# A change to a kernel

A Trainium2 kernel in raw Bass. Each change is traced through the code before it is run; then its result is given, and at the end why.

## The inputs

From the reference program:

~~~python
D_MODEL = 1024
BATCH = 1
SEQ = 256
DEPTH = 1
D_MIX = D_MODEL
ATTN_WIDTH = D_MIX // 2
N_DIFF_HEADS = 4
DIFF_HEAD_DIM = ATTN_WIDTH // (2 * N_DIFF_HEADS)
DIFF_V_DIM = 2 * DIFF_HEAD_DIM
ATTN_QK = N_DIFF_HEADS * 2 * DIFF_HEAD_DIM
POOL_WIDTH = D_MIX - ATTN_WIDTH
POOL_WINDOWS = (2, 4, 8, 16)
N_POOL_GROUPS = len(POOL_WINDOWS)
POOL_GROUP_DIM = POOL_WIDTH // N_POOL_GROUPS
D_IN_PROJ = 2 * ATTN_QK + ATTN_WIDTH + POOL_WIDTH
ROPE_THETA = 500000.0
ROPE_DIM = DIFF_HEAD_DIM // 4
Q_BLOCK = 128
N_EXPERTS = 32
TOP_K = 4
D_EXPERT = D_MODEL
SWIGLU_LIMIT = 7.0
SWIGLU_ALPHA = 1.702
MOE_BLOCK = 128
PLE_DIM = 256
EPS = 1e-6
N_Q_HEADS = 8
N_KV_HEADS = 2
GROUP = N_Q_HEADS // N_KV_HEADS
HEAD_DIM = 64
ROT_DIM = HEAD_DIM // 4
WINDOW = 128
ATTN_BLOCK = 128
ATTN_WIDTH_2 = N_Q_HEADS * HEAD_DIM
KV_WIDTH = N_KV_HEADS * HEAD_DIM
HGRN_HEADS = 4
HGRN_KEY_DIM = 128
HGRN_VAL_DIM = 128
HGRN_KEY_WIDTH = HGRN_HEADS * HGRN_KEY_DIM
HGRN_WIDTH = HGRN_HEADS * HGRN_VAL_DIM
def setup_inputs(seed=0):
    out = dict(first_inputs(seed))
    for name, value in second_inputs(seed + 1).items():
        if name != "x":
            out[name + "_2"] = value
    return out
def setup_inputs(seed=0):
    import zlib
    import numpy as np
    out = dict(_drawn_inputs(seed))
    spreads = {}
    factors = {'lam_k2': 5.372,
     'b_gate': 3.732,
     'b_up': 8.0,
     'b_down': 6.212,
     'ple_gate_norm': 6.747,
     'ple_post_norm': 5.24,
     'norm1_w_2': 4.134,
     'q_norm_w_2': 8.0,
     'k_norm_w_2': 7.299,
     'attn_sinks_2': 200.0,
     'hgrn_lower_bounds_2': 2.836,
     'hgrn_norm_w_2': 20.326,
     'b_router_group_2': 64.0,
     'b_router_expert_2': 64.0,
     'norm2_w_2': 8.0,
     'w_router_group_2': 3.638,
     'w_router_expert_2': 3.527,
     'w_gate_experts_2': 3.305,
     'w_up_experts_2': 3.115,
     'w_down_experts_2': 3.111}
    for name, (base, spread) in spreads.items():
        noise = np.random.default_rng([zlib.crc32(name.encode()), seed]).standard_normal(out[name].shape)
        drawn = base * np.exp(spread * noise) if base else spread * noise
        out[name] = __import__('jax').numpy.asarray(drawn.astype(out[name].dtype))
    for name, factor in factors.items():
        out[name] = (out[name] * factor).astype(out[name].dtype)
    return out
~~~

## The kernel

This version passes the check below. Parts that the changes do not touch are left out, as marked.

~~~python
import math
from contextlib import ExitStack
import numpy as np
import concourse.bass as bass
from concourse import mybir
from concourse.bass import ds
F32 = mybir.dt.float32
I32 = mybir.dt.int32
ALU = mybir.AluOpType
ACT = mybir.ActivationFunctionType
X = mybir.AxisListType.X
P = 128
T = 256
TT = T // P
D = 1024
DC = D // P
EPS = 1e-6
# ... lines 18 to 23 left out
SLOTS = 6
SLOT = 4096
ROPE_THETA = 500000.0
ROT = 16
# ... lines 28 to 35 stand in the diff
    def sem(name):
        if name not in sems:
            sems[name] = ctx.enter_context(nc.semaphore(name))
        return sems[name]
    def sb(name, shape, dt=F32):
        return ctx.enter_context(nc.sbuf_tensor(name, shape, dt))
    with ctx:
        ring = sb("ring", [P, SLOTS, SLOT])
        h = sb("h", [P, TT, D])
        xs = sb("xs", [P, TT, D])
        xT = sb("xT", [P, DC, T])
        Z = sb("Z", [P, TT, 4864])
        scr = sb("scr", [P, 9216])
        ps = ctx.enter_context(nc.psum_tensor("ps", [P, 8, 512], F32))
        ident = sb("ident", [P, P])
# ... lines 51 to 60 left out
        gcol = sb("gcol", [P, 5, DC])
# ... lines 62 to 66 left out
        trig = sb("trig", [P, 2, 4, 8])
        qkw = sb("qkw", [P, 2, 64])
        qkw2 = sb("qkw2", [P, 2, 64])
        lams = sb("lams", [P, 4, 64])
        subln = sb("subln", [P, P])
        brt = sb("brt", [P, E])
        brt2 = sb("brt2", [P, 36])
        sinks = sb("sinks", [P, 8])
        lbc = sb("lbc", [P, 2, 4])
        lb = sb("lb", [P, 3, 4])
        hnorm = sb("hnorm", [P, P])
        st = sb("st", [P, 160])
        lst = sb("lst", [1, 48], I32)
        def bank(k):
            return ps[:, k, :]
        ss, ms, rt, rstd = (st[:, 2 * k:2 * k + 2] for k in range(4))
# ... lines 83 to 88 stand in the diff
        wT = scr[:, 6144:7680].rearrange("p (g q) -> p g q", q=P)
        poolT = scr[:, 7680:8704].rearrange("p (g t) -> p g t", t=T)
        poolM = Z[:, 0, 2048:4096].rearrange("p (s g t) -> p s g t", s=2, g=4)
        wpool = Z[:, 1, 2048:2560].rearrange("p (g d) -> p g d", g=4)
        pscale = Z[:, 1, 2560:3072]
        post = Z[:, 1, 3840:4864]
# ... lines 95 to 109 left out
        y = moe[:, 2920:3432]
        pick_bias = moe[:, 3432:3432 + CAP]
        gates_T = moe[0:E, 3496:3496 + T]
        rows = (scr[:, 1024:1536], moe[:, 3432:3688])
# ... lines 114 to 120 stand in the diff
        middle = [(cols("w_ple_proj", 0, 1024), 4), (cols("w_ple_gate", 0, 512), 6), (cols("w_ple_gate", 512, 512), 8),
                  (cols(W2, 0, 512), 10), (cols(W2, 512, 256), 12), (cols(W2, 768, 512), 14),
                  (cols(W2, 1280, 512), 16), (cols(W2, 1792, 512), 18), (cols(W2, 2304, 512), 20),
                  (cols(W2, 2816, 512), 22), (cols(W2, 3328, 512), 24), (cols(W2, 3840, 512), 26),
# ... lines 125 to 130 left out
        HC = (4, 2)
# ... lines 132 to 137 left out
        def expert_loads(k, e, s0):
            def src(name, text, **sizes):
# ... lines 140 to 205 left out
            at += n
        full = [sem(f"slot_full{s}") for s in range(SLOTS)]
        free = [sem(f"slot_free{s}") for s in range(SLOTS)]
        block = ctx.enter_context(nc.Block())
# ... lines 210 to 220 stand in the diff
                        first(s)
                        sp.dma_start(dst, src).then_inc(full[s], 16)
                with sp.Fori(1, E // PAIR[k]) as n:
                    for u in range(PAIR[k]):
                        for s, dst, src in expert_loads(k, n * PAIR[k] + u, PER[k] * u):
                            sp.wait_ge(free[s], n + FREE0[k][s])
                            sp.dma_start(dst, src).then_inc(full[s], 16)
                sp.wait_ge(sem("list"), k + 1)
                n = sp.value_load(lst[0:1, 0:1], min_val=0, max_val=NLIST)
                with sp.If(n > 0):
                    with sp.Fori(0, n) as i:
                        e = sp.value_load(lst[0:1, ds(i + 1, 1)], min_val=0, max_val=E - 1)
                        seen = [0] * SLOTS
                        for s, dst, src in expert_loads(k, e, 0):
                            if not seen[s]:
                                sp.wait_ge(free[s], E // PAIR[k] + FREE0[k][s])
                                sp.wait_ge(sem(f"over_free{k}_{s}"), i)
                            seen[s] = 1
                            sp.dma_start(dst, src).then_inc(sem(f"over_full{k}_{s}"), 16)
                    sp.wait_ge(sem(f"over_free{k}_{PER[k] - 1}"), n)
                    sp.sem_inc(sem("over_left"), 1)
            experts(0, lambda s: sp.wait_ge(sem("proj"), 2 * s + 2) if s < 4 else sp.wait_ge(sem("out1"), 2 * s - 6))
            for i, ((src, c, n), _) in enumerate(middle):
                s = i % SLOTS
                if i < SLOTS:
                    sp.wait_ge(free[s], E)
                else:
                    sp.wait_ge(sem("dense2"), middle[i - SLOTS][1])
                sp.dma_start(slot(s, c, n), src).then_inc(full[s], 16)
            last_use = [max(x[1] for x in middle[s::SLOTS]) for s in range(SLOTS)]
            experts(1, lambda s: sp.wait_ge(sem("dense2"), last_use[s]))
            for a in range(TT):
                sp.wait_ge(sem("moe_out"), TT + a + 1)
                sp.dma_start(out[0, a * P:(a + 1) * P, :], h[:, a, :]).then_inc(sem("stored"), 16)
            sp.wait_ge(sem("stored"), 16 * TT)
        @block.gpsimd
        def _(pool):
            done = [0]
            def step(ins):
                ins.then_inc(sem("pool_chain"), 1)
                done[0] += 1
                pool.wait_ge(sem("pool_chain"), done[0])
# ... lines 263 to 266 left out
            pool.affine_select(out=ident[:, :], in_=ident[:, :], compare_op=ALU.not_equal, fill=1.0, base=0,
                               pattern=[[-1, P]], channel_multiplier=1).then_inc(sem("ident"), 1)
# ... lines 269 to 298 left out
            pool.wait_ge(sem("ident"), 1)
# ... lines 300 to 305 left out
            pool.wait_ge(sem("mix_ready"), 4)
            for dst, src in ((wrt[:, :, 0:E], w["w_router"][0].rearrange("(p c) e -> p c e", p=P)),
# ... lines 308 to 312 left out
                pool.dma_start(dst, src).then_inc(sem("router_loaded"), 16)
# ... lines 314 to 322 left out
            for dst, src in ((wrt[:, :, 0:4], w["w_router_group_2"][0].rearrange("(p c) e -> p c e", p=P)),
                             (wrt[:, :, 4:36], w["w_router_expert_2"][0].rearrange("(p c) e -> p c e", p=P))):
                pool.dma_start(dst, src).then_inc(sem("router_loaded"), 16)
        @block.scalar
        def _(act):
            def load(dst, src, name="small_loaded"):
                act.dma_start(dst, src, allow_slow_non_contiguous=src.shape[-1] * src.ap[-1][0] != src.shape[-1]).then_inc(sem(name), 16)
            def norm(k, ready):
                for a in range(TT):
                    ready(a)
                    act.activation(xs[:, a, :], h[:, a, :], ACT.Square,
# ... lines 334 to 340 stand in the diff
            def small(dst, src):
                n_small[0] += 1
# ... lines 343 to 395 stand in the diff
                    act.wait_ge(sem("group_max"), 1)
                    for a in range(TT):
                        act.activation(few[:, 100 + 4 * a:104 + 4 * a], logit[:, a, 0:4], ACT.Exp, bias=few[:, 8 + a:9 + a],
                                       accum_out=few[:, 12 + a:13 + a]).then_inc(sem("group_exp"), 1)
# ... lines 400 to 403 left out
                if k == 0:
                    act.wait_ge(sem("gates_turned"), 1)
                    act.copy(gates_T, bank(7)[0:E, 0:T]).then_inc(sem("gates_copied"), 1)
                def sigmoid(q, p, n, s0):
                    if k == 0:
                        after(act, k, q, "dve", "gate_min", p)
                        act.activation(act_t, act_g, ACT.Sigmoid, scale=1.702).then_inc(done_by(q, "act", "sigmoid"), 1)
# ... lines 411 to 413 left out
                def leave_back(q, p):
                    after(act, k, q, "pe", "back", p)
                    act.copy(back, bank(7)[:, 0:T]).then_inc(done_by(q, "act", "back"), 1)
                def leave_hid(q, p):
                    after(act, k, q, "pe", "hid", p)
                    lo, n = ((T, T), (0, P))[k]
                    act.copy(hid[:, lo:lo + n], bank(7)[:, T:T + n]).then_inc(done_by(q, "act", "hid"), 1)
                def leave_y(q, p, n, s0):
                    stage(act, k, q, n, s0, "down")
                    act.copy(y[:, 0:(512, 256)[k]], bank((7, 5)[k])[:, 0:(512, 256)[k]]).then_inc(done_by(q, "act", "y"), 1)
                def leave_rows(q, p):
                    after(act, k, q, "pe", "gathered", p)
                    act.copy(rows[k], bank(6)[:, 0:(512, 256)[k]]).then_inc(done_by(q, "act", "rows"), 1)
# ... lines 427 to 459 left out
            experts(0, lambda a: act.wait_ge(sem("residual"), 3 + a))
# ... lines 461 to 467 left out
            act.wait_ge(sem("mean_sq"), EMB_NTH)
            act.activation(rt, ms, ACT.Sqrt).then_inc(sem("root"), 1)
# ... lines 470 to 474 left out
            def leave(i):
# ... lines 476 to 486 left out
                elif i < 12:
                    lo = 768 + 512 * ((i - 8) // 2)
                    ins = act.copy(Z[:, a, lo:lo + 512], b)
                else:
                    lo = 1792 + 512 * ((i - 12) // 2)
# ... lines 492 to 495 left out
            act.wait_ge(sem("mean_sq"), QK2_NTH)
            act.activation(qrt[:, 0:20], qms[:, 0:20], ACT.Sqrt).then_inc(sem("root"), 1)
# ... lines 498 to 508 left out
            for a, sc in enumerate((sA0, sA1)):
                act.wait_ge(sem("row_max"), 3 + a)
                for g in range(8):
                    act.activation(sc[:, g, :], sc[:, g, :], ACT.Exp, bias=qss[:, 8 * a + g:8 * a + g + 1],
                                   accum_out=qms[:, 8 * a + g:8 * a + g + 1]).then_inc(sem("probs"), 1)
            act.activation(qrt[:, 0:16], qrt[:, 0:16], ACT.Exp).then_inc(sem("sink_exp"), 1)
# ... lines 515 to 519 left out
            for a in range(TT):
                act.wait_ge(sem("hgrn_o"), a + 1)
                act.activation(o2_sq[:, 512 * a:512 * (a + 1)], bank(6 + a), ACT.Square).then_inc(sem("o_squares"), 1)
            act.wait_ge(sem("mean_sq"), HG_NTH)
            act.activation(qrt[:, 0:8], qms[:, 0:8], ACT.Sqrt).then_inc(sem("root"), 1)
            for b in (1, 3):
                act.wait_ge(sem("mix_turned"), 4 + b + 1)
                act.copy(xT[:, 4:8, (b // 2) * P:(b // 2 + 1) * P],
                         bank(b).rearrange("p (g t) -> p g t", g=4)).then_inc(sem("mix_copied_act"), 1)
            experts(1, lambda a: act.wait_ge(sem("residual"), 7 + a))
        @block.vector
        def _(dve):
            done = [0]
            def step(ins):
                ins.then_inc(sem("dve_chain"), 1)
                done[0] += 1
                dve.wait_ge(sem("dve_chain"), done[0])
            tt, ts, stt = dve.tensor_tensor, dve.tensor_scalar, dve.scalar_tensor_tensor
            def norm(k):
                dve.wait_ge(sem("norm_sumsq"), 2 * (k + 1))
                ts(ms, ss, 1.0 / D, EPS, ALU.mult, ALU.add).then_inc(sem("mean_sq"), 1)
                dve.wait_ge(sem("root"), NORM_NTH[k])
                step(dve.reciprocal(rstd, rt))
                for a in range(TT):
                    ts(xs[:, a, :], h[:, a, :], rstd[:, a:a + 1], None, ALU.mult).then_inc(sem("norm_xs"), 1)
                for b in range(4):
                    a, half = b // 2, b % 2
                    dve.wait_ge(sem("norm_turned"), 4 * k + b + 1)
                    tt(xT[:, 4 * half:4 * half + 4, a * P:(a + 1) * P], bank(b).rearrange("p (c t) -> p c t", c=4),
                       gcol[:, k, 4 * half:4 * half + 4, None].broadcast_to([P, 4, P]), ALU.mult)\
                        .then_inc(sem("norm_xT"), 1)
            def head_rms(src, ngroup, width, junk, nth):
                step(tt(junk, src, src, ALU.mult))
                step(dve.tensor_reduce(qss[:, 0:ngroup], junk, X, ALU.add))
                ts(qms[:, 0:ngroup], qss[:, 0:ngroup], 1.0 / width, EPS, ALU.mult, ALU.add).then_inc(sem("mean_sq"), 1)
                dve.wait_ge(sem("root"), nth)
                step(dve.reciprocal(qrs[:, 0:ngroup], qrt[:, 0:ngroup]))
            def rope(view, which, ngroup):
                half = ROT // 2
                sin, cos = (trig[:, f, 2 * which:2 * which + 2, None, :].broadcast_to([P, TT, ngroup, half])
                            for f in range(2))
                t1, t2 = view[:, :, :, 0:half], view[:, :, :, half:ROT]
                r = [tmp[:, 256 * k:256 * k + TT * ngroup * half].rearrange("p (a g k) -> p a g k", a=TT, g=ngroup)
                     for k in range(4)]
                for k, (x, y) in enumerate(((t1, cos), (t2, sin), (t2, cos), (t1, sin))):
# ... lines 565 to 572 stand in the diff
            step(tt(ang[:, :, :], posf[:, :, None].broadcast_to([P, 4, 8]),
                    freq[:, None, :].broadcast_to([P, 4, 8]), ALU.mult))
            turns = tmp[:, 0:64].rearrange("p (f s k) -> p f s k", f=2, s=4)
            big = float(1.5 * 2 ** 23)
# ... lines 577 to 585 left out
            for c in (c1, c2, c3):
                step(stt(out=red[:, :, :, :], in0=turns, scalar=-c, in1=red[:, :, :, :], op0=ALU.mult, op1=ALU.add))
            step(ts(red[:, 1], red[:, 1], math.pi / 2, None, ALU.add))
# ... lines 589 to 633 stand in the diff
            ts(qss[:, 8:16], qrs[:, 8:16], -1.0, None, ALU.mult).then_inc(sem("row_max"), 1)
# ... lines 635 to 640 stand in the diff
                step(ts(qrs[:, 8 * a + 4:8 * a + 8], qrs[:, 8 * a + 4:8 * a + 8], lam[:, 4:5], None, ALU.mult))
                step(tt(sc, sc, qrs[:, 8 * a:8 * a + 8, None].broadcast_to([P, 8, keys]), ALU.mult))
# ... lines 643 to 667 stand in the diff
                dve.wait_ge(sem("logits"), k + 1)
                dve.wait_ge(sem("router_loaded"), 16 * (6, 8)[k])
                step(tt(logit[:, :, 0:NR[k]], bank(4)[:, 0:TT * NR[k]].rearrange("p (a e) -> p a e", a=TT),
                        (brt, brt2)[k][:, None, 0:NR[k]].broadcast_to([P, TT, NR[k]]), ALU.add))
                lg = logit[:, :, off:off + E]
                if k == 1:
# ... lines 674 to 685 left out
                    ts(few[:, 8:10], few[:, 4:6], -1.0, None, ALU.mult).then_inc(sem("group_max"), 1)
# ... lines 687 to 696 left out
                ts(few[:, 0:TT], top[:, :, 0], -1.0, None, ALU.mult).then_inc(sem("top"), 1)
# ... lines 698 to 833 left out
            ts(ms, ss, 1.0 / D, EPS, ALU.mult, ALU.add).then_inc(sem("mean_sq"), 1)
            dve.wait_ge(sem("root"), EMB_NTH)
# ... lines 836 to 856 left out
            ts(qms[:, 0:20], qss[:, 0:20], 1.0 / 64, EPS, ALU.mult, ALU.add).then_inc(sem("mean_sq"), 1)
            dve.wait_ge(sem("root"), QK2_NTH)
# ... lines 859 to 865 left out
                dve.wait_ge(sem("qk_turned"), 4 + k + 1)
# ... lines 867 to 886 left out
            for k in range(4):
                kv, half = k % 2, k // 2
# ... lines 889 to 899 left out
                ts(qss[:, 8 * a:8 * a + 8], m, -1.0, None, ALU.mult).then_inc(sem("row_max"), 1)
# ... lines 901 to 950 left out
            for a in range(TT):
                dve.wait_ge(sem("pv"), 2 + a + 1)
                tt(ao[:, a, :].rearrange("p (g d) -> p g d", d=64), bank(6 + a).rearrange("p (g d) -> p g d", d=64),
                   qrs[:, 8 * a:8 * a + 8, None].broadcast_to([P, 8, 64]), ALU.mult).then_inc(sem("branch_ready"), 1)
            level(6)
            for a in range(TT):
                dve.wait_ge(sem("branch_turned"), a + 1)
                dve.tensor_copy(Z[:, a, 0:512], bank(4 + a)).then_inc(sem("branch_copied"), 1)
# ... lines 959 to 965 left out
            ts(qms[:, 0:8], qss[:, 0:8], 1.0 / P, EPS, ALU.mult, ALU.add).then_inc(sem("mean_sq"), 1)
            dve.wait_ge(sem("root"), HG_NTH)
            step(dve.reciprocal(qrs[:, 0:8], qrt[:, 0:8]))
            step(tt(o, po, qrs[:, 0:8, None].broadcast_to([P, 8, P]), ALU.mult))
            for a in range(TT):
                v = o2[:, 512 * a:512 * (a + 1)]
                tt(v, v, Z[:, a, 1280:1792], ALU.mult).then_inc(sem("branch_ready"), 1)
            for b in range(4):
# ... lines 974 to 976 left out
                tt(xs[:, a, r], bank(b), Z[:, a, 1792 + 512 * n:2304 + 512 * n], ALU.mult).then_inc(sem("branch_a"), 1)
            for a in range(TT):
                dve.wait_ge(sem("branch_turned"), a + 3)
                dve.tensor_copy(Z[:, a, 768:1280], bank(4 + a)).then_inc(sem("branch_copied"), 1)
            dve.wait_ge(sem("branch_a"), 4)
            for b in range(4):
# ... lines 983 to 987 left out
                tt(xs[:, a, r], xs[:, a, r], t, ALU.add).then_inc(sem("mixed"), 1)
            for b in (0, 2):
                dve.wait_ge(sem("mix_turned"), 4 + b + 1)
                dve.tensor_copy(xT[:, 0:4, (b // 2) * P:(b // 2 + 1) * P],
                                bank(b).rearrange("p (g t) -> p g t", g=4)).then_inc(sem("mix_copied_dve"), 1)
            for b in range(4):
# ... lines 994 to 996 left out
                tt(v, bank(4 + b), v, ALU.add).then_inc(sem("residual"), 1)
            experts(1)
        @block.tensor
        def _(pe):
            def turn(dst, src, c, stride, n, who):
                for i in range(n):
                    last = pe.transpose(dst[:, i * P:(i + 1) * P], src[:, c + i:c + i + stride * (P - 1) + 1:stride], ident[:, :])
                last.then_inc(sem(who), 1)
            def norm(k):
                for b in range(4):
                    if b % 2 == 0:
# ... lines 1008 to 1046 stand in the diff
                    last = pe.matmul(bank(4 + c)[:, i * P:(i + 1) * P], qkT[r, i, 0:P], qkT[r, 4 + i, 0:P],
                                     start=True, stop=True)
# ... lines 1049 to 1089 stand in the diff
                pe.wait_ge(sem("router_loaded"), 16 * (6, 8)[k])
                for a in range(TT):
                    for c in range(DC):
                        last = pe.matmul(bank(4)[:, NR[k] * a:NR[k] * (a + 1)], xT[:, c, a * P:(a + 1) * P],
                                         wrt[:, c, 0:NR[k]], start=c == 0, stop=c == DC - 1)
                last.then_inc(sem("logits"), 1)
                pe.wait_ge(sem("norm_xT"), 4 * (F_NORM, N2_NORM)[k] + 4)
# ... lines 1097 to 1163 left out
                def hid_turn(q, p):
                    after(pe, k, q, "dve", "hidden", p)
                    for c in range(HC[0] if k == 0 else 0):
                        dst = bank(5)[:, c * P:(c + 1) * P] if c < HC[k] - 2 else bank(7)[:, T + c % 2 * P:T + (c % 2 + 1) * P]
# ... lines 1168 to 1291 left out
            pe.wait_ge(sem("norm_xT"), 4 * G_NORM + 4)
# ... lines 1293 to 1304 left out
            for b in range(4):
# ... lines 1306 to 1308 left out
                dense(bank(4 + b), tile(a), lambda c: v[:, c, :], DC).then_inc(sem("dense2"), 1)
            norm(N1_NORM)
            pe.wait_ge(sem("norm_xT"), 4 * N1_NORM + 4)
            def project(i):
# ... lines 1313 to 1319 left out
                if i in (4, 5, 6, 7):
                    for x in range(2):
                        lo = (2 * a + x) * P
                        last = dense(bank(i % 2)[:, x * T:(x + 1) * T], lambda c: v[:, c, lo:lo + P],
                                     lambda c: xT[:, c, :], DC)
                else:
                    last = dense(bank(i % 2)[:, 0:n], tile(a), lambda c: v[:, c, :], DC)
# ... lines 1327 to 1333 stand in the diff
                last.then_inc(sem("qk_turned"), 1)
            for a in range(TT):
                last = pe.transpose(bank(6)[:, a * P:(a + 1) * P], Z[:, a, 512:640], ident[:, :])
            last.then_inc(sem("qk_turned"), 1)
# ... lines 1338 to 1383 left out
            def turn_p(ks):
                for k in ks:
# ... lines 1386 to 1392 left out
                    for i in range(4):
                        src = sA0[:, g0 + i, :] if k < 2 else sA1[:, g0 + i, (k // 2 - 1) * P:(k // 2) * P]
# ... lines 1395 to 1452 left out
            for b in range(4):
                a, n = b // 2, b % 2
                dense(bank((6, 7, 4, 5)[b]), lambda c: Z[:, a, 768 + c * P:768 + (c + 1) * P],
                      lambda c: v_h[:, c, 512 * n:512 * (n + 1)], 4).then_inc(sem("dense2"), 1)
# ... lines 1457 to 1471 stand in the diff
         "norm1_w_2", "w_in_2", "q_norm_w_2", "k_norm_w_2", "attn_sinks_2", "hgrn_lower_bounds_2", "hgrn_norm_w_2",
         "w_branch_attn_2", "w_branch_hgrn_2", "w_out_2", "norm2_w_2", "w_router_group_2", "b_router_group_2",
         "w_router_expert_2", "b_router_expert_2", "w_gate_experts_2", "w_up_experts_2", "w_down_experts_2"]
def kernel(**inputs):
# ... lines 1476 to 1487 left out
~~~

## The check

Each version is built for the chip and then run in the instruction-level simulator with its race detector on. The run must end, and the outputs must be finite and agree with the reference within bounds. A version can fail by a data race, a semaphore race, a deadlock, NaN or inf, wrong values, a read of memory that it has not written, or a refusal by the build. The simulator fills memory that was never written with NaN and refuses most reads of bytes that still belong to an earlier tile.

## Change 1, to the kernel above

~~~diff
--- before.py
+++ after.py
@@ -28,8 +28,9 @@
 LEVELS = 7
 LAMBDA_INIT = 0.8 - 0.6 * math.exp(-0.3 * 0)
 A_NORM, F_NORM, G_NORM, N1_NORM, N2_NORM = range(5)
-NORM_NTH = (1, 4, 5, 7, 10)
-QK_NTH, SUB_NTH, EMB_NTH, QK2_NTH, HG_NTH = 2, 3, 6, 8, 9
+NORM_NTH = (1, 5, 6, 8, 11)
+QK_NTH, SUB_NTH, EMB_NTH, QK2_NTH, HG_NTH = (2, 3), 4, 7, 9, 10
+Q, K, U, V = range(4)
 def two_blocks(nc, w, out):
     ctx = ExitStack()
     sems = {}
@@ -83,6 +84,7 @@
         qss, qms, qrt, qrs = (st[:, 8 + 32 * k:40 + 32 * k] for k in range(4))
         lam = st[:, 136:144]
         qkT = scr[:, 0:2048].rearrange("p (g t) -> p g t", t=T)
+        sq = scr[:, 0:2048].rearrange("p (a n) -> p a n", a=TT)
         sc1 = scr[:, 2048:4096].rearrange("p (g k) -> p g k", k=T)
         sc0 = scr[:, 4096:5120].rearrange("p (g k) -> p g k", k=P)
         tmp = scr[:, 5120:6144]
@@ -114,7 +116,10 @@
         def cols(name, lo, n):
             src = w[name][0].rearrange("(p c) n -> p c n", p=P)
             return src[:, :, lo:lo + n], src.shape[1], n
-        front = [cols("w_in", 512 * k, 512) for k in range(4)] + [cols("w_out", 512 * k, 512) for k in range(2)]
+        PARTS = (K, Q, U, V)
+        PART_LO = {Q: 0, K: 512, V: 1024, U: 1536}
+        front = [cols("w_in", PART_LO[part], 512) for part in PARTS]
+        front += [(w["w_out"][0].rearrange("(c p) n -> p c n", p=P)[:, :, 512 * k:512 * (k + 1)], DC, 512) for k in range(2)]
         def slot(s, c, n):
             return ring[:, s, 0:c * n].rearrange("p (c n) -> p c n", c=c)
         W2 = "w_in_2"
@@ -210,11 +215,27 @@
         @block.sync
         def _(sp):
             for a in range(TT):
-                sp.dma_start(h[:, a, :], w["x"][0, a * P:(a + 1) * P, :]).then_inc(sem("x_loaded"), 16)
-            for k, name in enumerate(("attn_norm", "ffn_norm", "ple_gate_norm", "norm1_w_2", "norm2_w_2")):
-                sp.dma_start(gcol[:, k, :], w[name][0].rearrange("(p c) -> p c", p=P)).then_inc(sem("gains_loaded"), 16)
+                sp.dma_start(h[:, a, :], w["x"][0, a * P:(a + 1) * P, :]).then_inc(sem(f"x_loaded{a}"), 16)
+            sp.dma_start(gcol[:, A_NORM, :], w["attn_norm"][0].rearrange("(p c) -> p c", p=P)).then_inc(sem("gain_loaded"), 16)
             for s, (src, c, n) in enumerate(front):
                 sp.dma_start(slot(s, c, n), src).then_inc(full[s], 16)
+            n_late = [0]
+            def late(dst, src):
+                n_late[0] += 1
+                sp.dma_start(dst, src, allow_slow_non_contiguous=src.shape[-1] * src.ap[-1][0] != src.shape[-1])\
+                    .then_inc(sem("late_loaded"), 16)
+            for k, name in enumerate(("ffn_norm", "ple_gate_norm", "norm1_w_2", "norm2_w_2")):
+                late(gcol[:, k + 1, :], w[name][0].rearrange("(p c) -> p c", p=P))
+            for k, name in enumerate(("q_norm_w_2", "k_norm_w_2")):
+                late(qkw2[:, k, :], w[name][0].partition_broadcast(P))
+            late(brt[:, :], w["b_router"][0].partition_broadcast(P))
+            late(brt2[:, 0:4], w["b_router_group_2"][0].partition_broadcast(P))
+            late(brt2[:, 4:36], w["b_router_expert_2"][0].partition_broadcast(P))
+            late(post, w["ple_post_norm"][0].partition_broadcast(P))
+            late(sinks[:, :], w["attn_sinks_2"][0].partition_broadcast(P))
+            late(lbc[:, :, :], w["hgrn_lower_bounds_2"].rearrange("l (h p) -> p l h", p=P))
+            late(hnorm[:, :], w["hgrn_norm_w_2"][0].partition_broadcast(P))
+            assert n_late[0] == N_LATE
             def experts(k, first):
                 for u in range(PAIR[k]):
                     for s, dst, src in expert_loads(k, u, PER[k] * u):
@@ -334,7 +355,7 @@
                                    accum_out=ss[:, a:a + 1]).then_inc(sem("norm_sumsq"), 1)
                 act.wait_ge(sem("mean_sq"), NORM_NTH[k])
                 act.activation(rt, ms, ACT.Sqrt).then_inc(sem("root"), 1)
-            norm(A_NORM, lambda a: act.wait_ge(sem("x_loaded"), 16 * TT))
+            norm(A_NORM, lambda a: act.wait_ge(sem(f"x_loaded{a}"), 16))
             for k, name in enumerate(("positions", "positions_2")):
                 load(posi[:, 2 * k:2 * k + 2], w[name][0].rearrange("(a p) -> p a", p=P), "pos_loaded")
             n_small = [0]
@@ -343,53 +364,62 @@
                 load(dst, src)
             for k, name in enumerate(("q_norm", "k_norm")):
                 small(qkw[:, k, :], w[name][0].partition_broadcast(P))
-                small(qkw2[:, k, :], w[name + "_w_2"][0].partition_broadcast(P))
             for k, name in enumerate(("lam_q1", "lam_k1", "lam_q2", "lam_k2")):
                 small(lams[:, k, :], w[name][0].partition_broadcast(P))
             small(subln[:, :], w["subln"][0].partition_broadcast(P))
             small(pscale, w["pool_scale"][0].partition_broadcast(P))
             small(wpool, w["w_pool"][0].rearrange("g c d -> c g d"))
-            small(brt[:, :], w["b_router"][0].partition_broadcast(P))
-            small(brt2[:, 0:4], w["b_router_group_2"][0].partition_broadcast(P))
-            small(brt2[:, 4:36], w["b_router_expert_2"][0].partition_broadcast(P))
-            small(post, w["ple_post_norm"][0].partition_broadcast(P))
-            small(sinks[:, :], w["attn_sinks_2"][0].partition_broadcast(P))
-            small(lbc[:, :, :], w["hgrn_lower_bounds_2"].rearrange("l (h p) -> p l h", p=P))
-            small(hnorm[:, :], w["hgrn_norm_w_2"][0].partition_broadcast(P))
             assert n_small[0] == N_SMALL
+            def leave_z(j):
+                part, a = PARTS[j // 2], j % 2
+                act.wait_ge(sem("proj"), j + 1)
+                act.wait_ge(sem("rstd"), 1)
+                if part in (Q, K):
+                    act.activation(sq[:, a, 512 * part:512 * (part + 1)], bank(j % 2), ACT.Square, scale=rstd[:, a:a + 1])\
+                        .then_inc(sem("squares"), 1)
+                lo = PART_LO[part]
+                act.activation(Z[:, a, lo:lo + 512], bank(j % 2), ACT.Identity, scale=rstd[:, a:a + 1]).then_inc(sem("z_copied"), 1)
+            for j in range(2):
+                leave_z(j)
+            act.wait_ge(sem("mean_sq"), QK_NTH[0])
+            act.activation(qrt[:, 16:32], qms[:, 16:32], ACT.Sqrt).then_inc(sem("root"), 1)
             act.wait_ge(sem("angles"), 1)
             act.activation(trig[:, :, :, :], red[:, :, :, :], ACT.Sin).then_inc(sem("trig"), 1)
-            for j in range(8):
-                act.wait_ge(sem("proj"), j + 1)
-                act.copy(Z[:, j % 2, (j // 2) * 512:(j // 2 + 1) * 512], bank((4 + j) % 8)).then_inc(sem("z_copied"), 1)
-                if j == 5:
-                    act.wait_ge(sem("mean_sq"), QK_NTH)
-                    act.activation(qrt, qms, ACT.Sqrt).then_inc(sem("root"), 1)
+            for j in range(2, 4):
+                leave_z(j)
+            act.wait_ge(sem("mean_sq"), QK_NTH[1])
+            act.activation(qrt[:, 0:16], qms[:, 0:16], ACT.Sqrt).then_inc(sem("root"), 1)
+            for j in range(4, 6):
+                leave_z(j)
+            for a in range(TT):
+                act.wait_ge(sem("qk_turned"), 2 * a + 1)
+                act.copy(qkT[:, 0:4, a * P:(a + 1) * P],
+                         bank(4 + 2 * a).rearrange("p (g t) -> p g t", g=4)).then_inc(sem("q_copied"), 1)
             act.wait_ge(sem("pooled"), 1)
             for g in range(2):
-                act.copy(poolT[:, 2 * g:2 * g + 2, :], bank(4 + g).rearrange("p (g t) -> p g t", g=2)).then_inc(sem("pool_copied"), 1)
-            for a in range(TT):
-                act.wait_ge(sem("qk_turned"), 2 * a + 1)
-                act.copy(qkT[:, 0:4, a * P:(a + 1) * P],
-                         bank((6, 0)[a]).rearrange("p (g t) -> p g t", g=4)).then_inc(sem("q_copied"), 1)
+                act.copy(poolT[:, 2 * g:2 * g + 2, :], bank(2 + g).rearrange("p (g t) -> p g t", g=2)).then_inc(sem("pool_copied"), 1)
             act.wait_ge(sem("lam_sums"), 1)
             act.activation(lam[:, 2:4], lam[:, 0:2], ACT.Exp).then_inc(sem("lam_exp"), 1)
             act.wait_ge(sem("row_max"), 1)
             for g in range(8):
                 act.activation(sc0[:, g, :], sc0[:, g, :], ACT.Exp, bias=qss[:, g:g + 1],
                                accum_out=qms[:, g:g + 1]).then_inc(sem("probs"), 1)
+            leave_z(6)
             act.wait_ge(sem("row_max"), 2)
             for g in range(8):
                 act.activation(sc1[:, g, :], sc1[:, g, :], ACT.Exp, bias=qss[:, 8 + g:9 + g],
                                accum_out=qms[:, 8 + g:9 + g]).then_inc(sem("probs"), 1)
+            leave_z(7)
+            for a in range(TT):
+                act.wait_ge(sem("mix_turned"), a + 1)
+                act.copy(xT[:, 4:8, a * P:(a + 1) * P],
+                         bank(2 + a).rearrange("p (g t) -> p g t", g=4)).then_inc(sem("mix_copied_act"), 1)
             act.wait_ge(sem("w_turned"), 2)
-            act.copy(wT[:, 4:8, :], bank(5).rearrange("p (g q) -> p g q", g=4)).then_inc(sem("w_copied_act"), 1)
+            act.copy(wT[:, 4:8, :], bank(7).rearrange("p (g q) -> p g q", g=4)).then_inc(sem("w_copied_act"), 1)
             act.wait_ge(sem("mean_sq"), SUB_NTH)
             act.activation(qrt[:, 0:8], qms[:, 0:8], ACT.Sqrt).then_inc(sem("root"), 1)
-            for b in (1, 3):
-                act.wait_ge(sem("mix_turned"), b + 1)
-                act.copy(xT[:, 4:8, (b // 2) * P:(b // 2 + 1) * P],
-                         bank(1 + b).rearrange("p (g t) -> p g t", g=4)).then_inc(sem("mix_copied_act"), 1)
+            act.wait_ge(sem("mix_turned"), TT + 2)
+            act.copy(xT[:, 0:4, P:2 * P], bank(7).rearrange("p (g t) -> p g t", g=4)).then_inc(sem("mix_copied_act"), 1)
             def experts(k, ready):
                 norm((F_NORM, N2_NORM)[k], ready)
                 if k == 1:
@@ -565,8 +595,17 @@
                     step(tt(r[k], x, y, ALU.mult))
                 step(tt(t1, r[0], r[1], ALU.subtract))
                 tt(t2, r[2], r[3], ALU.add).then_inc(sem("roped"), 1)
-            dve.wait_ge(sem("gains_loaded"), 16 * 5)
-            norm(A_NORM)
+            dve.wait_ge(sem("gain_loaded"), 16)
+            for b in range(4):
+                a, half = b // 2, b % 2
+                dve.wait_ge(sem("norm_turned"), b + 1)
+                tt(xT[:, 4 * half:4 * half + 4, a * P:(a + 1) * P], bank(4 + b).rearrange("p (c t) -> p c t", c=4),
+                   gcol[:, A_NORM, 4 * half:4 * half + 4, None].broadcast_to([P, 4, P]), ALU.mult)\
+                    .then_inc(sem("norm_xT"), 1)
+            dve.wait_ge(sem("norm_sumsq"), 2)
+            ts(ms, ss, 1.0 / D, EPS, ALU.mult, ALU.add).then_inc(sem("mean_sq"), 1)
+            dve.wait_ge(sem("root"), NORM_NTH[A_NORM])
+            dve.reciprocal(rstd, rt).then_inc(sem("rstd"), 1)
             dve.wait_ge(sem("consts"), 1)
             dve.wait_ge(sem("pos_loaded"), 32)
             step(dve.tensor_copy(posf[:, :], posi[:, :]))
@@ -589,45 +628,41 @@
             pi = 3.1415925
             ts(red[:, :, :, :], red[:, :, :, :], pi, -pi, ALU.min, ALU.max).then_inc(sem("angles"), 1)
             dve.wait_ge(sem("small_loaded"), 16 * N_SMALL)
+            heads = Z[:, :, 0:1024].rearrange("p a (k g d) -> p a k g d", k=2, d=64)
+            sums_qk, means_qk, inv_qk = (v.rearrange("p (k a g) -> p k a g", k=2, a=TT) for v in (qss, qms, qrs))
+            for nth, part in zip(QK_NTH, (K, Q)):
+                dve.wait_ge(sem("squares"), 2 * (nth - 1))
+                step(dve.tensor_reduce(sums_qk[:, part], sq[:, :, 512 * part:512 * (part + 1)].rearrange("p a (g d) -> p a g d", d=64), X, ALU.add))
+                ts(means_qk[:, part], sums_qk[:, part], 1.0 / 64, EPS, ALU.mult, ALU.add).then_inc(sem("mean_sq"), 1)
+                dve.wait_ge(sem("root"), nth)
+                step(dve.reciprocal(qrs[:, 16 * part:16 * part + 16], qrt[:, 16 * part:16 * part + 16]))
+                dve.wait_ge(sem("z_copied"), 2 * (nth - 1))
+                v = heads[:, :, part]
+                step(tt(v, v, inv_qk[:, part, :, :, None].broadcast_to([P, TT, 8, 64]), ALU.mult))
+                step(tt(v, v, qkw[:, part, None, None, :].broadcast_to([P, TT, 8, 64]), ALU.mult))
+                if part == K:
+                    dve.wait_ge(sem("trig"), 1)
+                rope(v, 0, 8)
             for k in range(2):
                 step(tt(lams[:, 2 * k, :], lams[:, 2 * k, :], lams[:, 2 * k + 1, :], ALU.mult))
             dve.tensor_reduce(lam[:, 0:2], lams[:, 0:4:2, :], X, ALU.add).then_inc(sem("lam_sums"), 1)
             step(ts(subln[:, :], subln[:, :], 1.0 - LAMBDA_INIT, None, ALU.mult))
-            qk = Z[:, :, 0:1024].rearrange("p a (g d) -> p a g d", d=64)
-            dve.wait_ge(sem("z_copied"), 4)
-            sq = scr[:, 0:2048].rearrange("p (a g d) -> p a g d", a=2, g=16)
-            step(tt(sq, qk, qk, ALU.mult))
-            step(dve.tensor_reduce(qss[:, 0:32].rearrange("p (a g) -> p a g", a=2), sq, X, ALU.add))
-            ts(qms, qss, 1.0 / 64, EPS, ALU.mult, ALU.add).then_inc(sem("mean_sq"), 1)
-            dve.wait_ge(sem("root"), QK_NTH)
-            step(dve.reciprocal(qrs, qrt))
-            dve.wait_ge(sem("trig"), 1)
-            for a in range(TT):
-                step(tt(qk[:, a], qk[:, a], qrs[:, 16 * a:16 * a + 16, None].broadcast_to([P, 16, 64]), ALU.mult))
-                for k in range(2):
-                    v = qk[:, a, 8 * k:8 * k + 8, :]
-                    step(tt(v, v, qkw[:, k, None, :].broadcast_to([P, 8, 64]), ALU.mult))
-            rope(qk, 0, 16)
             for a in range(TT):
                 dve.wait_ge(sem("qk_turned"), 2 * a + 2)
                 dve.tensor_copy(qkT[:, 4:8, a * P:(a + 1) * P],
-                                bank((7, 1)[a]).rearrange("p (g t) -> p g t", g=4)).then_inc(sem("k_copied"), 1)
-            for a in range(TT):
-                dve.wait_ge(sem("pool_y"), a + 1)
-                tt(xs[:, a, 512:1024], bank(2 + a), pscale, ALU.mult).then_inc(sem("mix_ready"), 1)
+                                bank(5 + 2 * a).rearrange("p (g t) -> p g t", g=4)).then_inc(sem("k_copied"), 1)
             for c in range(2):
                 dve.wait_ge(sem("scores"), c + 1)
                 step(stt(out=sc0[:, 4 * c:4 * c + 4, :], in0=bank(4 + c).rearrange("p (g k) -> p g k", g=4),
                          scalar=0.125, in1=mask_own[:, None, P:2 * P].broadcast_to([P, 4, P]),
                          op0=ALU.mult, op1=ALU.add))
-            dve.wait_ge(sem("z_copied"), 8)
             step(dve.tensor_reduce(qrs[:, 0:8], sc0, X, ALU.max))
             ts(qss[:, 0:8], qrs[:, 0:8], -1.0, None, ALU.mult).then_inc(sem("row_max"), 1)
             for k in range(4):
                 c, hp = k % 2, k // 2
                 dve.wait_ge(sem("scores"), 3 + k)
                 step(stt(out=sc1[:, 4 * c + 2 * hp:4 * c + 2 * hp + 2, :],
-                         in0=bank((6, 7, 0, 1)[k]).rearrange("p (g k) -> p g k", g=2),
+                         in0=bank((6, 7, 2, 3)[k]).rearrange("p (g k) -> p g k", g=2),
                          scalar=0.125, in1=mask_own[:, None, :].broadcast_to([P, 2, T]),
                          op0=ALU.mult, op1=ALU.add))
             step(dve.tensor_reduce(qrs[:, 8:16], sc1, X, ALU.max))
@@ -635,6 +670,9 @@
             dve.wait_ge(sem("lam_exp"), 1)
             step(tt(lam[:, 4:5], lam[:, 3:4], lam[:, 2:3], ALU.subtract))
             step(ts(lam[:, 4:5], lam[:, 4:5], -LAMBDA_INIT, None, ALU.add))
+            for a in range(TT):
+                dve.wait_ge(sem("pool_y"), a + 1)
+                tt(xs[:, a, 512:1024], bank(4 + a), pscale, ALU.mult).then_inc(sem("mix_ready"), 1)
             for a, sc, keys in ((0, sc0, P), (1, sc1, T)):
                 dve.wait_ge(sem("probs"), 8 * (a + 1))
                 step(dve.reciprocal(qrs[:, 8 * a:8 * a + 8], qms[:, 8 * a:8 * a + 8]))
@@ -643,25 +681,24 @@
                 tt(sc[:, 0:4, :], sc[:, 0:4, :], sc[:, 4:8, :], ALU.add).then_inc(sem("w_ready"), 1)
             for k in (0, 2):
                 dve.wait_ge(sem("w_turned"), k + 1)
-                dve.tensor_copy(wT[:, 4 * k:4 * k + 4, :], bank(4 + k).rearrange("p (g q) -> p g q", g=4)).then_inc(sem("w_copied_dve"), 1)
+                dve.tensor_copy(wT[:, 4 * k:4 * k + 4, :], bank(6).rearrange("p (g q) -> p g q", g=4)).then_inc(sem("w_copied_dve"), 1)
             for a in range(TT):
                 dve.wait_ge(sem("pv"), a + 1)
-                step(dve.tensor_copy(tmp[:, 512 * a:512 * a + 512], bank((7, 0)[a])))
+                step(dve.tensor_copy(tmp[:, 512 * a:512 * a + 512], bank(2 + a)))
             o = tmp.rearrange("p (g d) -> p g d", d=P)
             head_rms(o, 8, P, scr[:, 0:1024].rearrange("p (g d) -> p g d", d=P), SUB_NTH)
             step(tt(o, o, qrs[:, 0:8, None].broadcast_to([P, 8, P]), ALU.mult))
             for a in range(TT):
                 tt(xs[:, a, 0:512].rearrange("p (g d) -> p g d", d=P), o[:, 4 * a:4 * a + 4, :],
                    subln[:, None, :].broadcast_to([P, 4, P]), ALU.mult).then_inc(sem("mix_ready"), 1)
-            for b in (0, 2):
-                dve.wait_ge(sem("mix_turned"), b + 1)
-                dve.tensor_copy(xT[:, 0:4, (b // 2) * P:(b // 2 + 1) * P],
-                                bank(1 + b).rearrange("p (g t) -> p g t", g=4)).then_inc(sem("mix_copied_dve"), 1)
+            dve.wait_ge(sem("mix_turned"), TT + 1)
+            dve.tensor_copy(xT[:, 0:4, 0:P], bank(6).rearrange("p (g t) -> p g t", g=4)).then_inc(sem("mix_copied_dve"), 1)
+            dve.wait_ge(sem("late_loaded"), 16 * N_LATE)
             for b in range(4):
                 n, a = b // 2, b % 2
                 dve.wait_ge(sem("out1"), b + 1)
                 v = h[:, a, 512 * n:512 * n + 512]
-                tt(v, bank((5, 6, 7, 0)[b]), v, ALU.add).then_inc(sem("residual"), 1)
+                tt(v, bank((4, 5, 0, 1)[b]), v, ALU.add).then_inc(sem("residual"), 1)
             def experts(k):
                 norm((F_NORM, N2_NORM)[k])
                 off = NR[k] - E
@@ -1008,39 +1045,38 @@
                         pe.wait_ge(sem("norm_xs"), 2 * k + b // 2 + 1)
                     turn(bank(b), xs[:, b // 2, :], 4 * (b % 2), DC, 4, "norm_turned")
             pe.wait_ge(sem("ident"), 1)
-            norm(A_NORM)
-            pe.wait_ge(sem("norm_xT"), 4)
-            for j in range(8):
+            for b in range(4):
+                pe.wait_ge(sem(f"x_loaded{b // 2}"), 16)
+                turn(bank(4 + b), h[:, b // 2, :], 4 * (b % 2), DC, 4, "norm_turned")
+            def project_in(j):
                 u, a = j // 2, j % 2
+                pe.wait_ge(sem("norm_xT"), 2 * a + 2)
                 pe.wait_ge(full[u], 16)
+                if j >= 2:
+                    pe.wait_ge(sem("z_copied"), j - 1)
                 for c in range(DC):
-                    last = pe.matmul(bank((4 + j) % 8), xT[:, c, a * P:(a + 1) * P], slot(u, DC, 512)[:, c, :],
+                    last = pe.matmul(bank(j % 2), xT[:, c, a * P:(a + 1) * P], slot(u, DC, 512)[:, c, :],
                                      start=c == 0, stop=c == DC - 1)
                 last.then_inc(sem("proj"), 1)
-            pe.wait_ge(sem("z_copied"), 8)
+            for j in range(6):
+                project_in(j)
+            pe.wait_ge(sem("roped"), 2)
+            for k in range(4):
+                for i in range(4):
+                    lo = 512 * (k % 2) + P * i
+                    last = pe.transpose(bank(4 + k)[:, i * P:(i + 1) * P], Z[:, k // 2, lo:lo + P], ident[:, :])
+                last.then_inc(sem("qk_turned"), 1)
+            pe.wait_ge(sem("z_copied"), 6)
             pe.wait_ge(sem("consts"), 1)
             pe.wait_ge(sem("small_loaded"), 16 * N_SMALL)
             for g in range(4):
                 for s in range(2):
-                    last = pe.matmul(bank(4 + g // 2)[:, (g % 2) * T:(g % 2 + 1) * T],
+                    last = pe.matmul(bank(2 + g // 2)[:, (g % 2) * T:(g % 2 + 1) * T],
                                      Z[:, s, 1536 + g * P:1536 + (g + 1) * P], poolM[:, s, g, :],
                                      start=s == 0, stop=s == 1)
             last.then_inc(sem("pooled"), 1)
-            pe.wait_ge(sem("roped"), 1)
-            for k in range(4):
-                for i in range(4):
-                    lo = 512 * (k % 2) + P * i
-                    last = pe.transpose(bank((6, 7, 0, 1)[k])[:, i * P:(i + 1) * P], Z[:, k // 2, lo:lo + P], ident[:, :])
-                last.then_inc(sem("qk_turned"), 1)
-            pe.wait_ge(sem("pool_copied"), 2)
-            for a in range(TT):
-                for g in range(4):
-                    last = pe.matmul(bank(2 + a)[:, g * P:(g + 1) * P], poolT[:, g, a * P:(a + 1) * P], wpool[:, g, :],
-                                     start=True, stop=True)
-                last.then_inc(sem("pool_y"), 1)
             pe.wait_ge(sem("q_copied"), 2)
             pe.wait_ge(sem("k_copied"), 2)
-            lasts = {}
             for i in range(4):
                 for c in range(2):
                     r = slice(64 * c, 64 * c + 64)
@@ -1049,41 +1085,69 @@
                     if i == 3:
                         last.then_inc(sem("scores"), 1)
             for hp in range(2):
+                if hp == 1:
+                    pe.wait_ge(sem("pool_copied"), 2)
                 for i in range(2):
                     for c in range(2):
                         r = slice(64 * c, 64 * c + 64)
-                        last = pe.matmul(bank((6, 7, 0, 1)[2 * hp + c])[:, i * T:(i + 1) * T],
+                        last = pe.matmul(bank((6, 7, 2, 3)[2 * hp + c])[:, i * T:(i + 1) * T],
                                          qkT[r, 2 * hp + i, P:T], qkT[r, 6 + i - 2 + 2 * hp, :], start=True, stop=True)
                         if i == 1:
                             last.then_inc(sem("scores"), 1)
-            for k, (a, kt) in enumerate(((0, 0), (1, 0), (1, 1))):
+            project_in(6)
+            pe.wait_ge(sem("row_max"), 1)
+            for a in range(TT):
+                for g in range(4):
+                    last = pe.matmul(bank(4 + a)[:, g * P:(g + 1) * P], poolT[:, g, a * P:(a + 1) * P], wpool[:, g, :],
+                                     start=True, stop=True)
+                last.then_inc(sem("pool_y"), 1)
+            project_in(7)
+            def turn_w(k, a, kt, b):
                 pe.wait_ge(sem("w_ready"), a + 1)
                 for i in range(4):
                     src = (sc0, sc1)[a][:, i, kt * P:(kt + 1) * P]
-                    last = pe.transpose(bank(4 + k)[:, i * P:(i + 1) * P], src, ident[:, :])
+                    last = pe.transpose(bank(b)[:, i * P:(i + 1) * P], src, ident[:, :])
                 last.then_inc(sem("w_turned"), 1)
+            def turn_chunks(dst, src):
+                for i in range(4):
+                    last = pe.transpose(dst[:, i * P:(i + 1) * P], src[:, i * P:(i + 1) * P], ident[:, :])
+                last.then_inc(sem("mix_turned"), 1)
+            def out_half(b, half):
+                n, a = b // 2, b % 2
+                pe.wait_ge(full[4 + n], 16)
+                for c in range(4 * half, 4 * half + 4):
+                    last = pe.matmul(bank((4, 5, 0, 1)[b]), xT[:, c, a * P:(a + 1) * P], slot(4 + n, DC, 512)[:, c, :],
+                                     start=c == 4, stop=c == 3)
+                return last
+            turn_w(0, 0, 0, 6)
+            pe.wait_ge(sem("mix_ready"), TT)
+            for a in range(TT):
+                turn_chunks(bank(2 + a), xs[:, a, 512:1024])
             pe.wait_ge(sem("w_copied_dve"), 1)
-            for a in range(TT):
-                if a == 1:
-                    pe.wait_ge(sem("w_copied_dve"), 2)
-                    pe.wait_ge(sem("w_copied_act"), 1)
+            turn_w(1, 1, 0, 7)
+            turn_w(2, 1, 1, 6)
+            pe.wait_ge(sem("mix_copied_act"), 2)
+            pe.wait_ge(sem("z_copied"), 8)
+            out_half(0, 1)
+            pe.wait_ge(sem("w_copied_dve"), 2)
+            pe.wait_ge(sem("w_copied_act"), 1)
+            for a in range(TT):
                 for i in range(4):
                     for kt in range(a + 1):
-                        last = pe.matmul(bank((7, 0)[a])[:, i * P:(i + 1) * P], wT[:, 4 * (a + kt) + i, :],
+                        last = pe.matmul(bank(2 + a)[:, i * P:(i + 1) * P], wT[:, 4 * (a + kt) + i, :],
                                          Z[:, kt, 1024 + i * P:1024 + (i + 1) * P], start=kt == 0, stop=kt == a)
                 last.then_inc(sem("pv"), 1)
-            pe.wait_ge(sem("mix_ready"), 4)
+            for b in range(1, 4):
+                out_half(b, 1)
+            pe.wait_ge(sem("mix_ready"), 2 * TT)
+            for a in range(TT):
+                turn_chunks(bank(6 + a), xs[:, a, 0:512])
             for b in range(4):
-                turn(bank(1 + b), xs[:, b // 2, :], 4 * (b % 2), DC, 4, "mix_turned")
-            pe.wait_ge(sem("mix_copied_dve"), 2)
-            pe.wait_ge(sem("mix_copied_act"), 2)
-            for b in range(4):
-                n, a = b // 2, b % 2
-                pe.wait_ge(full[4 + n], 16)
-                for c in range(DC):
-                    last = pe.matmul(bank((5, 6, 7, 0)[b]), xT[:, c, a * P:(a + 1) * P], slot(4 + n, DC, 512)[:, c, :],
-                                     start=c == 0, stop=c == DC - 1)
-                last.then_inc(sem("out1"), 1)
+                if b == 0:
+                    pe.wait_ge(sem("mix_copied_dve"), 1)
+                elif b == 1:
+                    pe.wait_ge(sem("mix_copied_act"), 3)
+                out_half(b, 0).then_inc(sem("out1"), 1)
             def experts(k):
                 norm((F_NORM, N2_NORM)[k])
                 pe.wait_ge(sem("norm_xT"), 4 * (F_NORM, N2_NORM)[k] + 4)
@@ -1327,7 +1391,7 @@
                 last.then_inc(sem("dense2"), 1)
             for i in range(8):
                 project(i)
-            pe.wait_ge(sem("roped"), 2)
+            pe.wait_ge(sem("roped"), 3)
             for a in range(TT):
                 for i in range(4):
                     last = pe.transpose(bank(4 + a)[:, i * P:(i + 1) * P], Z[:, a, i * P:(i + 1) * P], ident[:, :])
@@ -1457,15 +1521,16 @@
             for b in range(4):
                 pe.wait_ge(sem("mixed"), 2 * (b // 2) + 2)
                 turn(bank(b), xs[:, b // 2, :], 4 * (b % 2), DC, 4, "mix_turned")
-            pe.wait_ge(sem("mix_copied_act"), 4)
-            pe.wait_ge(sem("mix_copied_dve"), 4)
+            pe.wait_ge(sem("mix_copied_act"), 5)
+            pe.wait_ge(sem("mix_copied_dve"), 3)
             for b in range(4):
                 n, a = b // 2, b % 2
                 pe.wait_ge(*middle_full(15 + n))
                 v = slot(3 + n, DC, 512)
                 dense(bank(4 + b), tile(a), lambda c: v[:, c, :], DC).then_inc(sem("dense2"), 1)
             experts(1)
-N_SMALL = 4 + 4 + 10
+N_SMALL = 2 + 4 + 3
+N_LATE = 4 + 2 + 7
 NAMES = ["x", "p", "positions", "attn_norm", "w_in", "q_norm", "k_norm", "lam_q1", "lam_k1", "lam_q2", "lam_k2",
          "subln", "w_pool", "pool_scale", "w_out", "ffn_norm", "w_router", "b_router", "w_gate", "b_gate", "w_up",
          "b_up", "w_down", "b_down", "ple_gate_norm", "w_ple_gate", "w_ple_proj", "ple_post_norm", "positions_2",
~~~

### Trace

1. Hunks in order.
 - Constants: `NORM_NTH` (1,5,6,8,11), `QK_NTH` (2,3), later counts raised by one, plus part names Q, K, U, V.
 - `sq` aliases scr 0:2048, which is also `qkT`.
 - `front`: `w_in` columns are loaded in the order K, Q, U, V, and `w_out` uses a (c p) row layout.
 - Sync: `x_loaded0/1`, `gain_loaded`, and thirteen `late` loads on `late_loaded`.
 - Scalar: `leave_z` scales by `rstd` and writes `sq`; qkT, pool, weight and mix copies move to other banks.
 - Vector: `norm(A_NORM)` is replaced by inline code, and head norms run per part. `mix_ready` is reordered, and the residual reads banks 4, 5, 0, 1.
 - Tensor: `norm(A_NORM)` is replaced by transposes of `h` into banks 4 to 7. `project_in` uses banks 0/1, and the output projection is split into halves.
 - Second block: `roped` 3, `mix_copied_act` 5, `mix_copied_dve` 3. `N_SMALL` is 9 and `N_LATE` is 13.

2. Are the `root`/`mean_sq` numbers consistent? The first norm is 1, K is 2, Q is 3, the sub-norm is 4, and F_NORM is 5 by `NORM_NTH[1]`. The embedding norm follows G's 6 as 7, N1 is 8, then 9, 10, 11. Each has one producer in that order, so the constants agree.

3. Load counts: `small` now covers 2 + 4 + 3 = 9, and `late` covers 4 gains + 2 + 7 = 13. The vector engine waits for `16 * N_LATE`, the full total, before the residual, so no partial DMA count is trusted. The A gain has its own semaphore.

4. First norm, by hand. The tensor engine waits for `x_loaded0`, then `x_loaded1`, and transposes `h` into banks 4..7, raising `norm_turned` to 4. The vector engine waits for 1..4, multiplies by the gain and raises `norm_xT` to 4. It then waits for `norm_sumsq` 2, sets `mean_sq` 1, waits for `root` 1 and sets `rstd`. `project_in(0)` needs `norm_xT` 2 and `project_in(1)` needs 4. `leave_z` applies the row scale and waits for `rstd`. Scaling rows after the matmul gives the same value as scaling before it. This inline code increments neither `norm_xs` nor any substitute for it; that is carried to step 10.

5. Banks 0/1 under `project_in`: j=2 waits for `z_copied` 1, j=6 for 5 and j=7 for 6. Each says the tile two earlier in that bank was read. The scalar engine reads a bank twice for K and Q, and only the second, later read increments `z_copied`; the page on PSUM calls ScalarE's queue strict FIFO, so the earlier read precedes it.

6. Can the front half stall? Scalar does j=0,1, then waits for `mean_sq` 2. The vector engine first makes angles, waits for `small_loaded` 144 and `squares` 2, and supplies it. Scalar then gives `root` 2 and the trig that K's rope needs. Q repeats this with `squares` 4 and count 3. `roped` reaches 2, the tensor engine turns into banks 4..7, and scalar copies banks 4 and 6 after j=4,5, while vector copies 5 and 7. No cycle appears. The qkT writes follow `roped` 2, which follows both reductions of `sq`, so the alias is ordered.

7. Banks during attention: the pool product fills 2/3, previously unused. Scores use 4/5 and 6/7 after `q_copied` 2 and `k_copied` 2, then 2/3 after `pool_copied` 2. `pool_y` into 4/5 waits for `row_max` 1, which follows both vector reads. `turn_w(0)` into bank 6 waits for `w_ready` 1, after all score reads in vector order. Bank 7 waits for `w_ready` 2, and reuse of bank 6 waits for `w_copied_dve` 1. The mix transposes in 2/3 are read before `mix_copied_act` 2, which is waited for before `pv` uses 2/3.

8. Split output sums: `out_half(b, 1)` starts at c=4 and `out_half(b, 0)` ends at c=3. Could another group clear the bits in between? The four banks are 4, 5, 0, 1, and the transposes in between use 6 and 7, with `pv` in 2/3. The Trainium skill's page on PSUM limits a `first_mm` clear to its own bank, so the partial sums survive. Bank 0/1 reuse waits for `z_copied` 8, and bank 4/5 reuse follows `mix_ready` 2.

9. Contraction order: `turn_chunks` takes contiguous columns, chunk c holding features 128c..128c+127, and `w_out` is now "(c p)". They agree. `mix_turned` ends at 2+2=4, so the second block's `4 + b + 1` holds. Act copies number 3 then +2 = 5; vector copies 1 then +2 = 3. `roped` is 2 then 3.

10. Does every other reader of the removed norm's counts still match? The unchanged vector `norm(k)` has `ts(xs[:, a, :], ...).then_inc(sem("norm_xs"), 1)`, two increments a call. The removed `norm(A_NORM)` supplied the first two. The tensor `norm(k)`, printed as context in the new version, still waits: `pe.wait_ge(sem("norm_xs"), 2 * k + b // 2 + 1)`. The next call is `experts(0)`, k = F_NORM = 1. At b=0 it wants 2·1 + 0 + 1 = 3.

11. Values at that point: after the residual, scalar runs its squares and waits for `mean_sq` 5; vector supplies it, scalar gives `root` 5, and vector issues two `norm_xs` increments from 0, reaching 2. It then waits at `norm_turned` >= 4·1 + 0 + 1 = 5, while the count is 4 from the first block. The tensor engine waits for `norm_xs` 3 before the transpose that raises `norm_turned` to 5. Could some left-out line raise `norm_xs`? In the old code the two counts per norm exactly fit 2k+1 and 2k+2, so the printed producers are the complete scheme, and no diff line adds another. Vector and tensor wait for each other.

12. Remaining places: the other per-norm counts, `norm_turned`, `norm_xT` and `norm_sumsq`, are still advanced by 4, 4 and 2 in the inline version, so only `norm_xs` falls short. No earlier race or bad read emerged in steps 4 to 9.

13. The forecast: the first half of block one should run through to the residual, and the kernel should then stop for certain on every schedule at F_NORM, the tensor engine stuck at `norm_xs` 3 with the count at 2 and the vector engine stuck at `norm_turned` 5 with the count at 4. This outranks any merely possible race.

Verdict before the run: it deadlocks (chance of passing: 4 in 100).

### Result

The version deadlocked.

~~~text
DeadlockException: Deadlock detected!
simulate(): machine quiescent with 45 timeline(s) still parked — deadlock:
  core 0 I-1060: parked on SemWait { wait: SyncWait { sync_type: semaphore, id: 206, ant_name: Some("norm_turned"), wait_mode: sem_ge_imm, wait_value: Some(5), wait_reg: None }, receive_overhead_ns: 7 }
  core 0 I-2261: parked on SemWait { wait: SyncWait { sync_type: semaphore, id: 217, ant_name: Some("norm_xs"), wait_mode: sem_ge_imm, wait_value: Some(3), wait_reg: None }, receive_overhead_ns: 29 }
[cut]
~~~

## Trying a fix

Steps 10 and 11 found it: `I-2261` is the tensor engine parked on `norm_xs` 3, `I-1060` the vector engine on `norm_turned` 5; the rest is cut. The wait must drop the first norm's two increments, since no row of `xs` is scaled there.

~~~diff
--- before.py
+++ after.py
@@ -1043,5 +1043,5 @@
                 for b in range(4):
                     if b % 2 == 0:
-                        pe.wait_ge(sem("norm_xs"), 2 * k + b // 2 + 1)
+                        pe.wait_ge(sem("norm_xs"), 2 * (k - 1) + b // 2 + 1)
                     turn(bank(b), xs[:, b // 2, :], 4 * (b % 2), DC, 4, "norm_turned")
             pe.wait_ge(sem("ident"), 1)
~~~

F_NORM now waits for `norm_xs` 1 and 2, which the vector engine supplies before it waits for `norm_turned` 5. Each later norm moves down by the same two counts, up to 7 and 8 for N2_NORM, so every wait still covers its own half of `xs`. The remaining risk is a fault that the deadlock hid, such as a left-out reader of a moved load or count; the printed counts agree, so a pass is likely. Chance of passing: 85 in 100.

The patched version passed the check.

The run confirms that the kernel gets past F_NORM and ends with outputs within bounds; the patched version was not run on a chip. The patch cures the fault: each wait again asks for the increment that follows the scaling of its own half of `xs`. It adds no order beyond that and gives up no part of the change. The printed code shows no other place to mend.

## Why change 1 failed

A wait for at least a count holds an absolute total, so its constant must be one that the increments can reach without the wait itself, and one that they reach only after the increment that the wait needs. The rule comes from the code: `2 * k + b // 2 + 1` numbers the norms from A. In the kernel before the change, `norm(A_NORM)` on the vector engine supplied the first two increments.

A chip would be expected to hang too: the waits are in the program, and the Trainium skill's page on debugging hangs lists unsatisfiable semaphore waits as a cause of hangs (not run).

The trace in hindsight. The forecast was right. Step 10 decided it, by asking who else reads the counts of the removed call, and step 11 followed the values to the stall. The values that the two waits want are in the message; the counts reached come from the code. Step 11 rested partly on left-out lines when it took the printed `norm_xs` producers as complete; the parked wait bears that out. The patched version passed with the rest of the change unaltered, which agrees with steps 2 to 9 and 12 for the simulator only.

To carry over. When a change replaces or removes a call, list every semaphore that the call incremented and recount each later wait on them, on every engine. Here the norm's other counts were kept up and only `norm_xs` was left two short.
